# A change to a kernel

A Trainium2 kernel in raw Bass. Each change is traced through the code before it is run; then its result is given, and at the end why.

## The inputs

From the reference program:

~~~python
D_MODEL = 1024
BATCH = 1
SEQ = 256
DEPTH = 2
D_MIX = 2 * D_MODEL
SSD_WIDTH = D_MIX // 2
SSD_HEAD_DIM = 64
SSD_HEADS = SSD_WIDTH // SSD_HEAD_DIM
SSD_GROUPS = 2
SSD_STATE = 64
SSD_CONV = 4
SSD_CHUNK = 128
D_XBC = SSD_WIDTH + 2 * SSD_GROUPS * SSD_STATE
D_SSD_IN = SSD_WIDTH + D_XBC + SSD_HEADS
MLSTM_WIDTH = D_MIX // 4
MLSTM_HEAD_DIM = 128
MLSTM_HEADS = MLSTM_WIDTH // MLSTM_HEAD_DIM
MLSTM_CONV = 4
MLSTM_CHUNK = 128
D_MLSTM_IN = 2 * MLSTM_WIDTH + 2 * MLSTM_HEADS
RWKV_WIDTH = D_MIX // 4
RWKV_HEAD_DIM = 64
RWKV_HEADS = RWKV_WIDTH // RWKV_HEAD_DIM
RWKV_DECAY_RANK = 64
RWKV_AAA_RANK = 64
RWKV_GATE_RANK = 128
D_RWKV_IN = 3 * RWKV_WIDTH + RWKV_DECAY_RANK + RWKV_AAA_RANK + RWKV_GATE_RANK
D_IN = D_SSD_IN + D_MLSTM_IN + D_RWKV_IN
D_FF = 2816
FFN_HALF = 0.5
EPS = 1e-6
RWKV_GN_EPS = 64e-5
_first_inputs = first_inputs
_narrow_inputs = first_inputs
DEPTH_2 = 1
ATTN_WIDTH = D_MODEL // 2
CONV_WIDTH = D_MODEL - ATTN_WIDTH
HEAD_DIM = 64
CONV_K = 3
def setup_inputs(seed=0):
    out = dict(first_inputs(seed))
    for name, value in second_inputs(seed + 1).items():
        if name != "x":
            out[name + "_2"] = value
    return out
def setup_inputs(seed=0):
    import zlib
    import numpy as np
    out = dict(_drawn_inputs(seed))
    spreads = {}
    factors = {}
    for name, (base, spread) in spreads.items():
        noise = np.random.default_rng([zlib.crc32(name.encode()), seed]).standard_normal(out[name].shape)
        drawn = base * np.exp(spread * noise) if base else spread * noise
        out[name] = jnp.asarray(drawn.astype(out[name].dtype))
    for name, factor in factors.items():
        out[name] = (out[name] * factor).astype(out[name].dtype)
    return out
~~~

## The kernel

This version passes the check below. Parts that the changes do not touch are left out, as marked.

~~~python
import collections
from contextlib import ExitStack
import numpy as np
import concourse.bass as bass
from concourse import mybir
F32 = mybir.dt.float32
I32 = mybir.dt.int32
F32R = mybir.dt.float32r
ALU = mybir.AluOpType
ACT = mybir.ActivationFunctionType
AX = mybir.AxisListType
T = 256
# ... lines 13 to 17 left out
SLOT = 2048
NSLOT = 3
# ... lines 20 to 47 left out
CC, CN = columns(CONST_SPEC)
# ... lines 49 to 77 left out
IN_TILES = ([RW0 + 128 * i for i in range(14)] + [ML0 + 128 * i for i in range(4)] + [2048, 2176]
# ... lines 79 to 83 left out
    def up(self, *event):
        self.n += 1
        if event:
            self.at[event] = self.n
        return self.sem, 1
    def on(self, *event):
        return self.sem, self.at[event] if Signal.known else 1
    def last(self):
        return self.sem, self.n
# ... lines 93 to 95 left out
    def wait_ge(self, sem, n):
        return self
    def then_inc(self, sem, n):
        return self
# ... lines 100 to 103 left out
    def activation(self, *a, **k):
        return self
    def tensor_tensor(self, *a, **k):
        return self
    def tensor_scalar(self, *a, **k):
        return self
    def scalar_tensor_tensor(self, *a, **k):
        return self
# ... lines 112 to 125 left out
        self.do, self.passed = engine, {}
    def wait_ge(self, sem, n):
        if n > self.passed.get(id(sem), 0):
            self.passed[id(sem)] = n
            self.do.wait_ge(sem, n)
# ... lines 131 to 133 left out
        before = len(out)
# ... lines 135 to 154 left out
def order_of(steps):
    order = []
    for turn in MIXER_ORDER.split():
        name, _, times = turn.partition("*")
# ... lines 159 to 180 left out
def hybrid_kernel(nc, xin, wst, lp, sp2, cst, out):
    ctx = ExitStack()
    with ctx:
# ... lines 184 to 192 left out
        w_act, w_dve = sig("w_act"), sig("w_dve")
        f_pe, f_act, f_dve, f_pool = sig("f_pe"), sig("f_act"), sig("f_dve"), sig("f_pool")
        p_pe, p_act, p_dve, p_pool = sig("p_pe"), sig("p_act"), sig("p_dve"), sig("p_pool")
        s_pe, s_act, s_dve, s_pool = sig("s_pe"), sig("s_act"), sig("s_dve"), sig("s_pool")
        r_pe, r_act, r_dve, r_pool = sig("r_pe"), sig("r_act"), sig("r_dve"), sig("r_pool")
        l_pe, l_act, l_dve = ([sig(f"l_{n}{j}") for j in range(4)] for n in ("pe", "act", "dve"))
        d_pe, d_act, d_dve, d_pool = sig("d_pe"), sig("d_act"), sig("d_dve"), sig("d_pool")
# ... lines 200 to 211 left out
        with ExitStack() as part_r:
            def sr0(name, shape):
                return part_r.enter_context(nc.sbuf_tensor(name, shape, F32R))
            ringr = sr0("ringr", [128, NSLOT, SLOT])
# ... lines 216 to 223 left out
        ring = sb("ring", [128, NSLOT, SLOT])
# ... lines 225 to 228 left out
        C = sb("C", [128, CC["gs"]])
# ... lines 230 to 233 left out
        SM = sb("SM", [128, 336])
        SQ = sb("SQ", [128, 2, T])
# ... lines 236 to 238 left out
        with ExitStack() as part_a:
            def sa(name, shape, dt=F32):
                return part_a.enter_context(nc.sbuf_tensor(name, shape, dt))
            MS = sa("MS", [128, 2048])
# ... lines 243 to 250 left out
            XE = sa("XE", [128, 2048])
            BIG = sa("BIG", [128, 16 * T])
            COL = sa("COL", [128, 512])
# ... lines 254 to 258 left out
        with ExitStack() as part_d:
# ... lines 260 to 264 left out
            XEr, BIGr, _, XMr, _, XCr = (sr(n, list(q.shape)) for n, q in (
                ("XEr", XE), ("BIGr", BIG), ("skip9", COL), ("XMr", XM), ("skip10", UP), ("XCr", XC)))
        with ExitStack() as part_b:
# ... lines 268 to 274 left out
            with ExitStack() as part_c:
                GT = part_c.enter_context(nc.sbuf_tensor("GT", [128, 2, T], F32))
                FP = part_c.enter_context(nc.sbuf_tensor("FP", [128, 4, T + 2], F32))
                FA = part_c.enter_context(nc.sbuf_tensor("FA", [128, 4, T], F32))
# ... lines 279 to 293 left out
        m0 = C[:, CC["m0"]:CC["m0"] + 128]
# ... lines 295 to 402 left out
        def dve_rsqrt(e, signal, src, n, scale, bias, at, event, floor=False):
# ... lines 404 to 423 left out
        squares = [SQ[:, 0, :], SQ[:, 1, :], FA[:, 0, :], FA[:, 1, :], FA[:, 2, :], FA[:, 3, :], GT[:, 0, :], GT[:, 1, :]]
# ... lines 425 to 630 left out
        def act_ffn(e, f):
            gu, dn, l = ffn_names(f)
            for j in range(NF):
# ... lines 634 to 653 left out
                if f == 4:
# ... lines 655 to 667 left out
                    e.do.activation(HT[:, j % 3, :], b[:, 0:T], ACT.Identity, scale=spc("fw", 88 + j), bias=spc("fb", j)).then_inc(*f_act.up("taken", f, j))
# ... lines 669 to 674 left out
            if f == 3:
                e.wait_ge(*m_dve.on("scales"))
                e.wait_ge(*f_pe.on("gu", f, NF - 1))
                e.do.activation(XQH[:, :, T:T + 2], sh1.unsqueeze(2).to_broadcast([128, KT, 2]), ACT.Copy).then_inc(*m_act.up("sh1"))
            for n in range(KT):
                for h in range(2):
                    if h == 1:
                        src = X2 if f == 4 else X
                        e.wait_ge(*f_dve.on("add", f, n))
                        if f < 4:
                            if f == 1:
                                e.wait_ge(*landed_lp(1))
                            e.do.activation((XQH if f == 3 else XNH)[:, n, 0:T], X[:, n, :], ACT.Copy, scale=next_scale(f, n)).then_inc(*f_act.up("xnh", f, n))
                        if n >= 2:
                            e.wait_ge(*f_pool.on("sum", f, n - 2))
                        e.do.activation(SQ[:, n % 2, :], src[:, n, :], ACT.Square).then_inc(*f_act.up("sq", f, n))
                        if f == 3:
                            if n >= 2:
                                e.wait_ge(*f_pool.on("sum2", n - 2))
                            e.do.activation(FA[:, n % 2, :], X[:, n, :], ACT.Square, scale=spc("fn", n)).then_inc(*f_act.up("sq2", n))
# ... lines 695 to 703 left out
        def act_tanh(e, f, j):
# ... lines 705 to 707 left out
            else:
                e.wait_ge(*f_dve.on("taken", f, j))
                e.do.activation(GT[:, j % 2, :], TT2[:, j % 3, :], ACT.Tanh, scale=0.5).then_inc(*f_act.up("tanh", f, j))
# ... lines 711 to 741 left out
        def dve_ffn(e, f):
# ... lines 743 to 772 left out
            if f == 3:
                e.wait_ge(*m_act.on("sh1"))
                e.do.tensor_tensor(XQL[:, :, T:T + 2], sh1.unsqueeze(2).to_broadcast([128, KT, 2]), XQH[:, :, T:T + 2].bitcast(F32), ALU.subtract).then_inc(*m_dve.up("sh1"))
            for n in range(KT):
                for h in range(2):
                    if h == 1:
# ... lines 779 to 792 left out
                        if f < 4:
                            e.wait_ge(*f_act.on("xnh", f, n))
                            xh, xl = (XQH, XQL) if f == 3 else (XNH, XNL)
                            e.do.scalar_tensor_tensor(xl[:, n, 0:T], X[:, n, :], next_scale(f, n), xh[:, n, 0:T].bitcast(F32),
                                                   ALU.mult, ALU.subtract).then_inc(*f_dve.up("xnl", f, n))
                    q = turn_of(dn, l, ("rows", n, h)) + AHEAD
# ... lines 799 to 801 left out
        def pool_hidden(e, f, j):
            e.wait_ge(*f_act.on("hh", f, j))
            e.do.tensor_tensor(HL[:, j, :], HT[:, j % 3, :], HH[:, j, :].bitcast(F32), ALU.subtract).then_inc(*f_pool.up("hl", f, j))
        def pool_ffn(e, f):
# ... lines 806 to 812 left out
            for n in range(KT):
                e.wait_ge(*f_act.on("sq", f, n))
# ... lines 815 to 826 left out
        def late(i):
# ... lines 828 to 833 left out
        lw, cu, aa, kn = (late(4 * i) for i in range(4))
# ... lines 835 to 858 left out
        def late_slot(l, n):
            return slot_at(place["w_in", l, ("two", EARLY - 3 + n)])
        def late_weights(of, l, u):
            return of[:, late_slot(l, u % 8 // 4), 512 * (u % 4):512 * (u % 4) + 512]
        def late_high(l, u):
            return ringr[:, late_slot(l, 2), 512 * (u % 4):512 * (u % 4) + 512]
        def late_at(step, ahead):
            u = step + ahead - 4 * EARLY
# ... lines 867 to 883 stand in the diff
            if k >= 6:
                e.wait_ge(*p_pe.on("tile", l, 2 * EARLY - 1))
            e.do.activation(xh_late[k], XN[:, k, :], ACT.Copy).then_inc(*p_act.up("xh", l, k))
        def dve_x_low(e, l, k):
            e.wait_ge(*p_act.on("xh", l, k))
            e.wait_ge(*s_pe.on("gates", l))
            e.do.tensor_tensor(XNr[:, k, :], XN[:, k, :], xh_late[k].bitcast(F32), ALU.subtract).then_inc(*p_dve.up("xl", l, k))
        def pe_proj(e, l):
            f = 2 * l
            for i in range(43):
                n, s, b = i // 2, i % 2, tile_bank(i)
                for half in range(2):
# ... lines 896 to 906 left out
                    if i < 40:
                        for kt in range(4 * half, 4 * half + 4):
                            at = slice(kt * 256 + s * 128, kt * 256 + s * 128 + 128)
                            if n < EARLY:
                                if i == 0:
                                    e.wait_ge(*f_dve.on("xnl", f, kt))
# ... lines 913 to 919 stand in the diff
                                at = slice((kt - 4 * half) * 128, (kt - 4 * half) * 128 + 128)
                                wl, wh = late_weights(ringr, l, u)[:, at], late_high(l, u)[:, at]
                                e.do.matmul(b[:, 0:T], wh, xh_late[kt], start=kt == 0, stop=False)
                                e.do.matmul(b[:, 0:T], wh, XNr[:, kt, :], start=False, stop=False)
                                m = e.do.matmul(b[:, 0:T], wl, xh_late[kt], start=False, stop=kt == KT - 1)
                        if i >= 2 * EARLY:
                            m.then_inc(*(p_pe.up("half", l, 2 * (i - 2 * EARLY) + half)))
                            if half:
                                p_pe.at["tile", l, i] = p_pe.n
                        elif half:
                            m.then_inc(*p_pe.up("tile", l, i))
                    if half and i == 0:
                        e.wait_ge(*f_pool.on("sum", f, KT - 2))
                        e.wait_ge(*f_act.on("sq", f, KT - 1))
                        e.wait_ge(*f_dve.on("add", f, 0))
                        pe_rstd_sums(e, p_pe, ("sums", l), bank[0], [(ACC[:, :], SQ[:, 1, :])])
                    if half and i == 2:
                        e.wait_ge(*p_dve.on("rstd", l))
                        e.wait_ge(*f_dve.on("add", f, 1))
                        pe_rows(e, p_pe, ("rows", l), bank[1], row)
                    yield
        def act_proj(e, l):
            for i in range(43):
                act_late_high(e, l, late_at(2 * i, 3))
                yield
                act_late_high(e, l, late_at(2 * i + 1, 3))
                if split_at(i):
                    act_high(e, turn_of("w_in", l, ("two", i // 2)) + AHEAD)
                if i == 2:
                    e.wait_ge(*p_pe.on("rows", l))
# ... lines 950 to 962 left out
                if is_conv(i) or is_gate(i):
                    e.wait_ge(*p_pe.on("tile", l, i))
                if is_conv(i):
# ... lines 966 to 972 left out
                    e.do.activation(conved(channel(i)), tile_bank(i)[:, 0:T], ACT.Identity, scale=lpc(wn, 3 * nt + wb), bias=lpc(bn, wb)).then_inc(
                        *p_act.up("first", l, i))
                if is_gate(i):
                    e.do.activation(Y[:, gate(i), :], tile_bank(i)[:, 0:T], ACT.Copy, scale=0.5).then_inc(*p_act.up())
                    e.wait_ge(*p_dve.on("fourth" if i < 31 else "second", l, i - 3))
                    e.do.activation(TT2[:, i % 3, :], tile_bank(i)[:, 0:T], ACT.Tanh, scale=0.5).then_inc(*p_act.up("first", l, i))
                yield
        def act_own(e, l, i):
            e.wait_ge(*p_dve.on("first", l, i))
            e.do.activation(us[:, i, :], UP[:, i % 3, 1:T + 1], ACT.Copy, scale=own[:, i:i + 1]).then_inc(*p_act.up("own", l, i))
        def dve_first(e, l, i):
            e.wait_ge(*p_pe.on("tile", l, i))
# ... lines 985 to 1008 left out
        def dve_start(e, l):
# ... lines 1010 to 1014 left out
            for i in range(3):
                e.do.memset(RW[64:128, i * T:i * T + T], 0.0).then_inc(*p_dve.up())
            e.do.tensor_scalar(own, LP[:, LC["mu"]:LC["mu"] + 14], -1.0, 1.0, ALU.mult, ALU.add).then_inc(*p_dve.up())
            e.do.tensor_scalar(LP[:, LC["sw"]:LC["sn"]], LP[:, LC["sw"]:LC["sn"]], 0.5, None, ALU.mult).then_inc(*p_dve.up("start", l))
# ... lines 1019 to 1025 stand in the diff
                if i == 0:
                    e.wait_ge(*p_pe.on("sums", l))
                    dve_rsqrt(e, p_dve, bank[0][:, 0:2], 2, 1.0 / D, EPS, 0, ("rstd", l))
                if i == 1:
                    dve_first(e, l, 0)
# ... lines 1031 to 1044 left out
                if i == 13:
                    e.wait_ge(*p_pe.on("tile", l, 13))
                    e.do.memset(XP[:, :, 0:3], 0.0).then_inc(*p_dve.up("xpads", l))
                if 9 <= i < 12:
                    dve_x_low(e, l, 2 * i - 18)
                    dve_x_low(e, l, 2 * i - 17)
# ... lines 1051 to 1057 stand in the diff
        up = UP[:, :, :].rearrange("p n t -> p (n t)")
        mq, mk, kt0, qw = up[:, 0:256], up[:, 256:512], up[:, 512:640], up[:, 640:768]
        ww, wi, emt = ML[:, 0:256], ML[:, 256:384], ML[:, 384:640]
        cT, den, vw, vt_ = ML[:, 640:768], ML[:, 768:1024], ML[:, 1024:1152], ML[:, 1152:1408]
        w0c, nst = (ML[:, 1408 + i:1409 + i] for i in range(2))
        wT, vt = (q.rearrange("p (c n) -> p c n", c=2) for q in (ww, vt_))
        hs = XC[:, 8:12, :]
        def colv(c, i):
            return COL[:, c * 192 + i * 64:c * 192 + i * 64 + 64]
        def pe_scan(e, l):
# ... lines 1068 to 1078 left out
            e.wait_ge(*s_act.on("li", l))
            e.do.matmul(b[0:64, T:2 * T], ident[0:64, 4:68], li, start=True, stop=True).then_inc(*s_pe.up("li", l))
            for _ in range(6):
                yield
            e.wait_ge(*s_dve.on("rows", l))
# ... lines 1084 to 1088 left out
            e.do.matmul(b[:, 384:448], cum[:, 127:128].to_broadcast([64, 128]), ident[0:64, 0:64], start=True, stop=True)
            e.do.matmul(b[:, 448:512], mst[p64, :].to_broadcast([64, 128]), ident[0:64, 0:64], start=True, stop=True).then_inc(
                *s_pe.up("cols", l))
            yield
            for h in range(4):
# ... lines 1094 to 1096 left out
                e.wait_ge(*(s_act.on("num", l, h - 1) if h else s_act.on("cols", l)))
# ... lines 1098 to 1100 left out
                e.wait_ge(*s_act.on("qk", l, h))
# ... lines 1102 to 1105 left out
                sel = ident[:, 32 + h:33 + h].to_broadcast([128, 128])
                e.wait_ge(*s_act.on("kv", l, h))
                e.do.matmul(b[:, 0:T], sel, nmm2, start=True, stop=True)
                e.do.matmul(b[:, T:2 * T], sel, ex2, start=True, stop=True).then_inc(*s_pe.up("rows", l, h))
# ... lines 1110 to 1122 left out
                e.wait_ge(*s_act.on("state", l, h))
# ... lines 1124 to 1128 left out
                e.do.matmul(b[:, 384:512], nst.to_broadcast([128, 128]), qw, start=False, stop=True).then_inc(*s_pe.up("out", l, h))
# ... lines 1130 to 1132 left out
            e.wait_ge(*s_act.on("sq", l))
# ... lines 1134 to 1140 left out
            for i in range(2):
                e.wait_ge(*(s_dve.on("normed", l, 1) if i else s_dve.on("rstd", l)))
                pe_rows(e, s_pe, ("rstd rows", l, i), b, SM[:, 112 + 4 * i:116 + 4 * i])
                yield
            yield
        def act_scan(e, l):
# ... lines 1147 to 1149 left out
            e.do.activation(li, b[0:64, 0:T], ACT.Copy).then_inc(*s_act.up("li", l))
            e.do.activation(ab, z, ACT.Abs).then_inc(*s_act.up())
            e.wait_ge(*s_act.last())
            e.do.activation(ex, ab, ACT.Exp, scale=-1.0).then_inc(*s_act.up())
            e.do.activation(rate[p64, :], lpc("al", 0, p64), ACT.Exp).then_inc(*s_act.up("ex", l))
            yield
# ... lines 1156 to 1162 stand in the diff
                if h == 0:
                    e.wait_ge(*p_dve.on("second", l, 13))
                    e.wait_ge(*p_pe.on("tile", l, 13))
                e.do.activation(mq, b[:, 0:T], ACT.Copy).then_inc(*s_act.up())
                e.do.activation(mk, b[:, T:2 * T], ACT.Copy, scale=float(128 ** -0.5)).then_inc(*s_act.up("qk", l, h))
                yield
                e.wait_ge(*s_pe.on("kv", l, h))
                e.do.activation(kt0, b[:, 0:128], ACT.Copy, scale=float(128 ** -0.5)).then_inc(*s_act.up())
                e.do.activation(vt, b[:, 128:384].rearrange("p (c n) -> p c n", c=2), ACT.Copy).then_inc(*s_act.up("kv", l, h))
                yield
                yield
                e.wait_ge(*s_pe.on("rows", l, h))
                if h:
                    e.wait_ge(*s_dve.on("h", l, h - 1))
                e.do.activation(wi, b[:, 128:256], ACT.Exp, bias=COL[:, 480 + h:481 + h]).then_inc(*s_act.up())
                e.do.activation(emt, b[:, T:2 * T], ACT.Exp).then_inc(*s_act.up("wi", l, h))
                yield
                e.wait_ge(*s_dve.on("wt", l, h))
                e.do.activation(ww, ww, ACT.Exp).then_inc(*s_act.up("ww", l, h))
# ... lines 1182 to 1184 left out
                e.do.activation(cT, b[:, 0:128], ACT.Copy).then_inc(*s_act.up())
                e.do.activation(nst, b[:, 128:129], ACT.Copy).then_inc(*s_act.up("state", l, h))
                yield
                e.wait_ge(*s_pe.on("out", l, h))
                e.do.activation(den, b[:, 256:512], ACT.Abs).then_inc(*s_act.up("den", l, h))
                e.do.activation(conved(10 + h), b[:, 0:256], ACT.Copy).then_inc(*s_act.up("num", l, h))
# ... lines 1191 to 1193 left out
            e.do.activation(hs, Y[:, 8:12, :], ACT.Square).then_inc(*s_act.up("sq", l))
# ... lines 1195 to 1198 left out
            for h in range(4):
                e.wait_ge(*s_dve.on("normed", l, h))
                e.do.activation(XCr[:, 8 + h, :], Y[:, 8 + h, :], ACT.Copy).then_inc(*s_act.up("yh", l, 8 + h))
# ... lines 1202 to 1204 left out
        def dve_scan(e, l):
# ... lines 1206 to 1210 left out
            e.wait_ge(*s_act.on("ex", l))
# ... lines 1212 to 1241 left out
            e.do.scalar_tensor_tensor(gr, b[0:64, T:2 * T], lpc("ib", 0, p64), cum, ALU.add, ALU.subtract).then_inc(*s_dve.up())
# ... lines 1243 to 1252 left out
            e.do.tensor_tensor(ex, nmm, cum, ALU.subtract).then_inc(*s_dve.up("rows", l))
            yield
            yield
            for h in range(4):
# ... lines 1257 to 1261 left out
                e.wait_ge(*s_act.on("wi", l, h))
                for c in range(2):
                    e.do.scalar_tensor_tensor(wT[:, c, :], b[:, c * 128:c * 128 + 128], colv(c, 2)[:, 32 + h:33 + h], m0, ALU.add,
# ... lines 1265 to 1267 left out
                e.wait_ge(*s_act.on("ww", l, h))
# ... lines 1269 to 1289 left out
            for h in range(4):
                o = Y[:, 8 + h, :]
                e.wait_ge(*s_pe.on("rstd rows", l, h // 2))
# ... lines 1293 to 1295 left out
            for h in (1, 3):
                dve_y_low(e, s_act, s_dve, l, 8 + h)
            yield
        def dve_head(e, l, h):
            e.wait_ge(*s_act.on("den", l, h))
# ... lines 1301 to 1304 left out
            e.wait_ge(*s_act.on("num", l, h))
# ... lines 1306 to 1312 left out
        def dve_y_low(e, high, signal, l, k):
            yh, yl = y_parts(k)
            e.wait_ge(*high.on("yh", l, k))
            e.do.tensor_tensor(yl, Y[:, k, :], yh.bitcast(F32), ALU.subtract).then_inc(*signal.up("yl", l, k))
        def pool_y_low(e, high, signal, l, k):
            yh, yl = y_parts(k)
            e.wait_ge(*high.on("yh", l, k))
            e.do.tensor_tensor(yl, Y[:, k, :], yh.bitcast(F32), ALU.subtract).then_inc(*signal.up("yl", l, k))
        def y_on(l, k):
            dve, pool = (d_dve, d_pool) if k < 8 else (s_dve, s_pool) if k < 12 else (r_dve, r_pool)
            return (dve if k % 2 else pool).on("yl", l, k)
        def pool_scan(e, l):
            for _ in range(49):
                yield
            for h in (0, 2):
                pool_y_low(e, s_act, s_pool, l, 8 + h)
# ... lines 1329 to 1486 left out
        half = (slice(0, 64), slice(64, 128))
# ... lines 1488 to 1630 left out
        def act_duo(e, l, d):
            a, b = 2 * d, 2 * d + 1
            def take(j, src, dst, wait, event, scale=1.0):
                e.wait_ge(*l_pe[j].on(*wait))
                e.do.activation(dst, src, ACT.Copy, scale=scale).then_inc(*l_act[j].up(*event))
# ... lines 1636 to 1644 left out
            for j in (a, b):
                take(j, bank[2 + j].rearrange("p (a n) -> p a n", a=2), vkb[:, :, j, :], ("rows", l), ("rows", l))
# ... lines 1647 to 1663 left out
        def dve_duo(e, l, d):
            a, b = 2 * d, 2 * d + 1
            gb, XX, XT, X1, L, Wb, Lm, SA, RH, STs = ({j: lane_views(j)[i] for j in (a, b)} for i in range(10))
            lt4 = lt0.unsqueeze(1).to_broadcast([128, 4, 64])
# ... lines 1668 to 1671 left out
            e.do.tensor_tensor(c4(XT[b]), eye4, c4(XT[b]), ALU.subtract).then_inc(*l_dve[b].up())
# ... lines 1673 to 1676 left out
            e.do.tensor_tensor(c4(X1[a]), eye4, c4(Wb[a]), ALU.subtract).then_inc(*l_dve[a].up())
# ... lines 1678 to 1683 left out
            e.do.tensor_tensor(c4(XT[a]), eye4, c4(XT[a]), ALU.subtract).then_inc(*l_dve[a].up("X", l, 0))
            e.wait_ge(*l_dve[b].last())
            e.do.tensor_tensor(c4(X1[b]), eye4, c4(Wb[b]), ALU.subtract).then_inc(*l_dve[b].up("X", l, 0))
            yield
            for lev in range(1, 6):
# ... lines 1689 to 1694 left out
                for j in (a, b):
                    e.wait_ge(*l_pe[j].on("B", l, lev))
                    e.do.tensor_tensor(XX[j][:, 0:w], XX[j][:, 0:w], bank[2 + j][:, 0:w], ALU.subtract).then_inc(*l_dve[j].up("X", l, lev))
                yield
            yield
            masks = K64[:, 7:9, :].unsqueeze(2).to_broadcast([128, 2, 4, 64])
# ... lines 1701 to 1705 left out
            for j in (a, b):
                e.wait_ge(*l_pe[j].on("G", l, 1))
                e.do.tensor_tensor(gb[j][:, 2, :, :], c4(bank[2 + j][:, 0:256]), K64[:, 8, :].unsqueeze(1).to_broadcast([128, 4, 64]), ALU.mult).then_inc(
# ... lines 1709 to 1732 left out
        def pe_fin(e, l):
# ... lines 1734 to 1738 left out
            for j in range(4):
                e.wait_ge(*r_act.on("squares", l, j))
# ... lines 1741 to 1754 left out
        def act_fin(e, l):
            for j in range(4):
                e.wait_ge(*r_pe.on("cen", l, j))
                e.do.activation(fsq[:, j * T:j * T + T], bank[2 + j][:, 0:T], ACT.Square).then_inc(*r_act.up("squares", l, j))
# ... lines 1759 to 1765 left out
        def dve_fin(e, l):
            for j in range(4):
                e.wait_ge(*r_act.on("squares", l, j))
# ... lines 1769 to 1775 left out
            e.do.tensor_copy(frx.rearrange("p (n d) -> p n d", d=64), rn.unsqueeze(2).to_broadcast([128, 16, 64])).then_inc(*r_dve.up("heads rx", l))
# ... lines 1777 to 1786 left out
        def pool_fin(e, l):
            for _ in range(3):
# ... lines 1789 to 1792 left out
        cb = MS[:, 0:512].rearrange("p (n l) -> p n l", n=4)
        bt, dte, S0 = SM[:, 192:320], SM[:, 320:336], MS[:, 512:1024]
        m4s = [MS[:, 1024:1536], MS[:, 1536:2048]]
        xd, xe = XE[:, 0:1024], XE[:, 1024:2048]
        ces = [xe[:, 512 * g:512 * g + 512].rearrange("p (h l) -> p h l", h=4) for g in range(2)]
        Bf, Cf = BC[:, 0, :], BC[:, 1, :]
        def pe_ssd(e, l):
# ... lines 1800 to 1803 left out
            e.wait_ge(*f_dve.on("add", 2 * l, 7))
            for g in range(2):
                for c in range(2):
                    s, pg, o = c * 128, slice(64 * g, 64 * g + 64), (2 * c + g) * 128
                    if g > c:
# ... lines 1809 to 1815 stand in the diff
                s = c * 128
                for hf in range(2):
                    if hf:
                        e.wait_ge(*d_dve.on("xd", l, c, 0))
                    else:
                        e.wait_ge(*(d_dve.on("mix", l, 0, 3) if c else d_act.on("bt", l)))
# ... lines 1822 to 1825 left out
                    m.then_inc(*d_pe.up("xt", l, c, hf))
                    yield
                if c == 0:
                    yield
                    e.wait_ge(*d_dve.on("xe", l))
                    for g in range(2):
                        m = e.do.matmul(b[64 * g:64 * g + 64, :], bt[:, 64 * g:64 * g + 64], xe[:, 512 * g:512 * g + 512], start=True, stop=True)
                    m.then_inc(*d_pe.up("S0", l))
                    yield
                for i in range(4):
                    if i:
                        e.wait_ge(*d_dve.on("mix", l, c, i - 1))
                    else:
                        e.wait_ge(*(d_dve.on("xd", l, 1, 1) if c else d_act.on("S0", l)))
                    for n in range(4):
                        h = 8 * (n // 2) + 2 * i + n % 2
                        m = e.do.matmul(b[:, n * 128:n * 128 + 128], ident[:, h:h + 1].to_broadcast([128, 128]), cum2[:, s:s + 128],
                                        start=True, stop=True)
                    m.then_inc(*d_pe.up("rows", l, c, i))
                    yield
                    e.wait_ge(*d_dve.on("m4", l, c, i))
                    m4 = m4s[i % 2]
                    for g in range(2):
                        o = [b[64 * hh:64 * hh + 64, g * 128:g * 128 + 128] for hh in range(2)]
                        for hh in range(2):
                            h, n = 8 * g + 2 * i + hh, 2 * g + hh
                            m = e.do.matmul(o[hh], xd[:, h * 64:h * 64 + 64], m4[:, n * 128:n * 128 + 128], start=True, stop=c == 0)
                        if c:
                            for hh in range(2):
                                at = (2 * i + hh) * 64
                                m = e.do.matmul(o[hh], S0[:, at:at + 64], ces[g][:, 2 * (i % 2) + hh, :], start=False, stop=True)
                    m.then_inc(*d_pe.up("mix", l, c, i))
                    yield
# ... lines 1859 to 1865 stand in the diff
            for _ in range(3):
                yield
            e.wait_ge(*d_dve.on("rstd", l))
            pe_rows(e, d_pe, ("rstd rows", l), b, SM[:, 132:136])
            for _ in range(5):
# ... lines 1871 to 1879 stand in the diff
            e.wait_ge(*d_dve.on("dte", l))
            e.do.activation(dte, dte, ACT.Exp).then_inc(*d_act.up("dte", l))
            yield
            for c in range(2):
                yield
                yield
                if c == 0:
                    yield
                    e.wait_ge(*d_pe.on("S0", l))
                    e.do.activation(S0, b[:, :], ACT.Copy).then_inc(*d_act.up("S0", l))
# ... lines 1890 to 1897 stand in the diff
                            e.do.activation(ces[g][pg, n:n + 2, :], b[pg, 256 * g:256 * g + 256].rearrange("p (h l) -> p h l", h=2), ACT.Exp).then_inc(
                                *d_act.up("ce", l, i))
                    yield
                    yield
            for g in range(2):
                if g:
                    yield
                e.wait_ge(*d_dve.on("gated", l, g))
                e.do.activation((xd, xe)[g].rearrange("p (n t) -> p n t", t=T), Y[:, 4 * g:4 * g + 4, :], ACT.Square).then_inc(*d_act.up("sq", l, g))
            for _ in range(5):
                yield
            for k in range(8):
                e.wait_ge(*d_dve.on("normed", l, k))
                e.do.activation(y_parts(k)[0], Y[:, k, :], ACT.Copy).then_inc(*d_act.up("yh", l, k))
                if k % 2:
                    yield
# ... lines 1914 to 1923 stand in the diff
                for hf in range(2):
                    e.wait_ge(*d_pe.on("xt", l, c, hf))
                    e.do.tensor_tensor(xd[:, 512 * hf:512 * hf + 512].rearrange("p (h d) -> p h d", h=8), b[:, :].rearrange("p (h d) -> p h d", h=8),
                                       colv(c, 1)[:, 8 * hf:8 * hf + 8].unsqueeze(2).to_broadcast([128, 8, 64]), ALU.mult).then_inc(
                                           *d_dve.up("xd", l, c, hf))
                    yield
                if c == 0:
                    e.wait_ge(*d_act.on("dte", l))
                    e.wait_ge(*d_dve.last())
                    e.do.tensor_tensor(xe.rearrange("p (h d) -> p h d", h=16), xd.rearrange("p (h d) -> p h d", h=16),
                                       dte.unsqueeze(2).to_broadcast([128, 16, 64]), ALU.mult).then_inc(*d_dve.up("xe", l))
                    yield
                    e.wait_ge(*d_pe.on("S0", l))
                    e.do.memset(xe[64:128, 0:512], 0.0).then_inc(*d_dve.up())
                    e.do.memset(xe[0:64, 512:1024], 0.0).then_inc(*d_dve.up("zeros", l))
# ... lines 1939 to 1953 stand in the diff
                            pg, n = slice(64 * g, 64 * g + 64), 2 * (i % 2)
                            ce = ces[g][pg, n:n + 2, :]
                            e.do.tensor_tensor(ce, ce, Cf[pg, 128:256].unsqueeze(1).to_broadcast([64, 2, 128]), ALU.mult).then_inc(*d_dve.up("m4", l, c, i))
                    yield
                    e.wait_ge(*d_pe.on("mix", l, c, i))
                    for g in range(2):
                        o = XC[:, 4 * g + i, s:s + 128]
                        e.do.scalar_tensor_tensor(o, o, lpc("sd", 4 * g + i), b[:, g * 128:g * 128 + 128], ALU.mult, ALU.add).then_inc(
                            *d_dve.up("mix", l, c, i))
                    yield
            e.wait_ge(*p_dve.on("second", l, 39))
            e.wait_ge(*d_dve.last())
# ... lines 1966 to 1973 stand in the diff
            yield
            for k in range(8):
                e.wait_ge(*d_pe.on("rstd rows", l))
                e.do.scalar_tensor_tensor(Y[:, k, :], Y[:, k, :], lpc("sn", k), b[:, k // 4 * T:k // 4 * T + T], ALU.mult, ALU.mult).then_inc(
                    *d_dve.up("normed", l, k))
                if k % 2:
                    if k >= 5:
                        dve_y_low(e, d_act, d_dve, l, k - 4)
                    yield
            for k in (5, 7):
                dve_y_low(e, d_act, d_dve, l, k)
            yield
# ... lines 1986 to 1997 stand in the diff
                pool_y_low(e, d_act, d_pool, l, k)
            yield
        def out_turn(l, n):
            return turn_of("w_out", l, ("deep", n))
        def act_ahead(e, l):
            e.wait_ge(*d_pe.on("mix", l, 1, 3))
            e.wait_ge(*d_dve.on("mix", l, 1, 3))
            act_high(e, out_turn(l, 0), free=True)
            for _ in range(5):
# ... lines 2007 to 2011 left out
            for _ in range(3):
                yield
        def dve_ahead(e, l):
# ... lines 2015 to 2020 left out
            for _ in range(4):
# ... lines 2022 to 2053 left out
        def pe_out(e, l):
            for n in range(KT):
                if n >= 2:
                    e.wait_ge(*low_on(out_turn(l, n)))
                    e.wait_ge(*(r_dve.on("y", l, n - 2) if n < 6 else s_dve.on("normed", l, 3) if n == 6 else d_dve.on("normed", l, 7)))
                pe_out_part(e, l, n, 12 if n < 2 else 0, 16)
        def act_out(e, l):
            for n in range(KT):
                e.wait_ge(*o_dve.on("add", l, n))
                e.do.activation(XNH[:, n, 0:T], X[:, n, :], ACT.Copy, scale=lpc("n2", n)).then_inc(*o_act.up("xnh", l, n))
                if n >= 2:
                    e.wait_ge(*o_pool.on("sum", l, n - 2))
                e.do.activation(SQ[:, n % 2, :], X[:, n, :], ACT.Square).then_inc(*o_act.up("sq", l, n))
# ... lines 2067 to 2070 left out
        def dve_out(e, l):
            for n in range(KT):
                e.wait_ge(*o_pe.on(l, n))
                e.do.tensor_tensor(X[:, n, :], bank[n][:, 0:T], X[:, n, :], ALU.add).then_inc(*o_dve.up("add", l, n))
                e.wait_ge(*o_act.on("xnh", l, n))
                e.do.scalar_tensor_tensor(XNL[:, n, 0:T], X[:, n, :], lpc("n2", n), XNH[:, n, 0:T].bitcast(F32), ALU.mult, ALU.subtract).then_inc(
# ... lines 2077 to 2081 left out
        def pool_out(e, l):
            for n in range(KT):
                e.wait_ge(*o_act.on("sq", l, n))
# ... lines 2085 to 2092 left out
        def act_condition(e):
            e.wait_ge(*m_dve.on("c"))
            e.do.activation(MOD[:, 48:56], MOD[:, 56:64], ACT.Tanh, scale=0.5).then_inc(*m_act.up("tanh"))
# ... lines 2096 to 2116 left out
        def pe_project2(e):
            for i in range(24):
# ... lines 2119 to 2122 left out
                e.wait_ge(*(f_dve.on("add", 3, i) if i < 4 else q_act.on("tile", i - 2 if i >= 6 else i - 4)))
# ... lines 2124 to 2134 left out
                if i == 0:
                    e.wait_ge(*f_pool.on("sum", 3, KT - 2))
                    e.wait_ge(*f_act.on("sq", 3, KT - 1))
# ... lines 2138 to 2141 left out
                if i == 2:
                    e.wait_ge(*b_dve.on("rstd"))
                    e.wait_ge(*f_dve.on("add", 3, 7))
                    pe_rows(e, b_pe, ("rows",), bank[7], SM[:, 156:160])
# ... lines 2146 to 2152 left out
        def act_project2(e):
            for i in range(24):
                n, d, j, b = tile2(i)
                yield
                if i == 2:
                    e.wait_ge(*b_pe.on("rows"))
# ... lines 2159 to 2174 left out
        def act_bias2(e, i):
# ... lines 2176 to 2178 left out
            bias = SM[:, 168 + i % 2:169 + i % 2]
            e.do.activation(bias, b[:, T:T + 1], ACT.Copy, scale=f).then_inc(*q_act.up())
            e.wait_ge(*q_act.last())
            e.do.activation(o[:, j, :], o[:, j, :], ACT.Identity, bias=bias).then_inc(*q_act.up("tile", i))
# ... lines 2183 to 2309 left out
        def pe_norm2(e, i):
            b, sq = bank[6 + i], norm_squares(i)
# ... lines 2312 to 2638 left out
        def _(engine):
            tensor(Issue(engine))
        @blk.scalar
        def _(engine):
            scalar(Issue(engine))
        @blk.vector
        def _(engine):
            vector(Issue(engine))
        @blk.gpsimd
        def _(engine):
            gpsimd(Issue(engine))
        @blk.sync
        def _(engine):
# ... lines 2652 to 2655 left out
def lay_weights(w):
    plan = blocks()
    out = np.zeros((len(plan), 128, SLOT), np.float32)
    for i, (name, l, what) in enumerate(plan):
        a = w[name][l]
        kind = what[0]
        rows = a.reshape(-1, 128, a.shape[1])
# ... lines 2663 to 2670 left out
        else:
            n = what[1]
            if name == "w_in":
                cols = [IN_TILES[2 * n], IN_TILES[2 * n + 1]]
            else:
                cols = [256 * n, 256 * n + 128]
# ... lines 2677 to 2766 left out
~~~

## The check

Each version is built for the chip and then run in the instruction-level simulator with its race detector on. The run must end, and the outputs must be finite and agree with the reference within bounds. A version can fail by a data race, a semaphore race, a deadlock, NaN or inf, wrong values, a read of memory that it has not written, or a refusal by the build. The simulator fills memory that was never written with NaN and refuses most reads of bytes that still belong to an earlier tile. The race detector takes semaphore waits and drains, with what follows from them, as order. Queue order serves between TensorE's matmuls and transposes, except in the row-tile case below; on another engine it does not order a compute instruction's write after an earlier compute instruction's read, whatever the distance. It also counts as data races, when nothing orders them, two engines on one PSUM bank and 32-partition quadrant, reads included; two matmuls from different row tiles of one tiling mode into one bank and quadrant; and two Pool instructions in which different Q7 cores both read or both write the same 16 partitions, the cores being counted from each operand's start partition. A wait on an engine's compute instruction covers its earlier compute instructions. Most reads of SBUF or PSUM bytes last written under another tensor's name are refused, padding included.

## Change 1, to the kernel above

~~~diff
--- before.py
+++ after.py
@@ -867,17 +867,23 @@
             if u < 4:
                 return u // 2 + 3 if u in (-6, -4, -2, 0) else None
             return u if u < 52 else None
+        def late_pair_at(step):
+            u = late_at(step, 2)
+            return u - 1 if u in (1, 3) else u if u is not None and u >= 4 else None
         def act_late_high(e, l, u):
             if u is None:
                 return
             e.wait_ge(*(p_pe.on("half", l, u - 4) if u >= 4 else freed(place["w_in", l, ("two", EARLY - 1)])))
             e.wait_ge(s_late[u % 8], 16 * (u // 8 + 1 + (l * (7 if u % 8 < 4 else 6))))
             e.do.activation(late_high(l, u), late_weights(ring, l, u), ACT.Copy).then_inc(*w_act.up("late high", l, u))
+        def late_tile(of, l, u):
+            return of[:, late_slot(l, u % 8 // 4), 512 * (u % 4):512 * (u % 4) + 1024]
         def dve_late_low(e, l, u):
-            if u is None:
+            if u is None or u % 2:
                 return
-            e.wait_ge(*w_act.on("late high", l, u))
-            e.do.tensor_tensor(late_weights(ringr, l, u), late_weights(ring, l, u), late_high(l, u).bitcast(F32), ALU.subtract).then_inc(
+            e.wait_ge(*w_act.on("late high", l, u + 1))
+            high = ringr[:, late_slot(l, 2), 512 * (u % 4):512 * (u % 4) + 1024]
+            e.do.tensor_tensor(late_tile(ringr, l, u), late_tile(ring, l, u), high.bitcast(F32), ALU.subtract).then_inc(
                 *w_dve.up("late low", l, u))
         def act_x_high(e, l, k):
             e.wait_ge(*p_dve.on("normed", l, k // 4 * 4))
@@ -913,7 +919,7 @@
                                 m = three(e, b[:, 0:T], turn_of("w_in", l, ("two", n)), at, XNH[:, kt, 0:T], XNL[:, kt, 0:T], kt == 0, kt == KT - 1)
                             else:
                                 u = 2 * (i - 2 * EARLY) + half
-                                e.wait_ge(*w_dve.on("late low", l, u))
+                                e.wait_ge(*w_dve.on("late low", l, u - half))
                                 if i == 2 * EARLY:
                                     e.wait_ge(*p_act.on("xh", l, kt))
                                     e.wait_ge(*p_dve.on("xl", l, kt))
@@ -1019,7 +1025,7 @@
             e.wait_ge(*p_dve.last())
         def dve_proj(e, l):
             for i in range(43):
-                dve_late_low(e, l, late_at(2 * i, 2))
+                dve_late_low(e, l, late_pair_at(2 * i))
                 yield
                 if split_at(i):
                     dve_low(e, turn_of("w_in", l, ("two", i // 2)) + AHEAD)
@@ -1051,7 +1057,7 @@
                 if i == 13:
                     dve_x_low(e, l, 6)
                     dve_x_low(e, l, 7)
-                dve_late_low(e, l, late_at(2 * i + 1, 2))
+                dve_late_low(e, l, late_pair_at(2 * i + 1))
                 yield
         cum, ex, nmm, z, ab, sft, li, gr = (RW[0:64, i * T:i * T + T] for i in range(8))
         cum2, ex2, nmm2 = (RW[:, i * T:i * T + T] for i in range(3))
@@ -1156,7 +1162,10 @@
             for _ in range(7):
                 yield
             e.wait_ge(*s_pe.on("cols", l))
-            e.do.activation(COL[:, :], b[:, :], ACT.Copy).then_inc(*s_act.up("cols", l))
+            e.do.activation(COL[:, :], b[:, :], ACT.Copy).then_inc(*s_act.up())
+            e.wait_ge(*s_act.last())
+            negative = COL[:, 0:384].rearrange("p (c n) -> p c n", c=2)[:, :, 0:16]
+            e.do.activation(negative, negative, ACT.Copy, scale=-1.0).then_inc(*s_act.up("cols", l))
             yield
             for h in range(4):
                 e.wait_ge(*s_pe.on("qk", l, h))
@@ -1809,7 +1818,7 @@
                         e.wait_ge(*d_pe.last())
                     e.do.matmul(b[:, o:o + 128], Bf[pg, s:s + 128], Cf[pg, s:s + 128], start=True, stop=True).then_inc(*d_pe.up("cb", l))
             yield
-            e.wait_ge(*d_act.on("cb", l))
+            e.wait_ge(*d_dve.on("cb", l))
             e.do.transpose(b[:, 0:128], Bf[:, 0:128], ident).then_inc(*d_pe.up("bt", l))
             yield
             for c in range(2):
@@ -1859,7 +1868,7 @@
             for _ in range(3):
                 yield
             for g in range(2):
-                e.wait_ge(*d_pool.on("squares", l, g))
+                e.wait_ge(*d_dve.on("squares", l, g))
                 for c in range(2):
                     m = e.do.matmul(b[:, 2 * g + c:2 * g + c + 1], (xd, xe)[g][:, 128 * c:128 * c + 128], ones[:, 0:1], start=True, stop=True)
             m.then_inc(*d_pe.up("sums", l))
@@ -1871,9 +1880,6 @@
                 yield
         def act_ssd(e, l):
             b = bank[7]
-            e.wait_ge(*d_pe.on("cb", l))
-            e.wait_ge(*p_pe.on("tile", l, 13))
-            e.do.activation(MS[:, 0:512], b[:, :], ACT.Copy).then_inc(*d_act.up("cb", l))
             yield
             e.wait_ge(*d_pe.on("bt", l))
             e.do.activation(bt, b[:, 0:128], ACT.Copy).then_inc(*d_act.up("bt", l))
@@ -1890,8 +1896,11 @@
                     yield
                 for i in range(4):
                     m4 = m4s[i % 2]
-                    e.wait_ge(*d_dve.on("rows", l, c, i))
-                    e.do.activation(m4, m4, ACT.Exp).then_inc(*d_act.up("m4", l, c, i))
+                    e.wait_ge(*d_pe.on("rows", l, c, i))
+                    for n in range(4):
+                        h = 8 * (n // 2) + 2 * i + n % 2
+                        e.do.activation(m4[:, n * 128:n * 128 + 128], b[:, n * 128:n * 128 + 128], ACT.Exp, bias=colv(c, 0)[:, h:h + 1]).then_inc(
+                            *d_act.up("m4", l, c, i))
                     if c:
                         for g in range(2):
                             pg, n = slice(64 * g, 64 * g + 64), 2 * (i % 2)
@@ -1914,10 +1923,13 @@
             yield
         def dve_ssd(e, l):
             b = bank[7]
+            e.wait_ge(*d_pe.on("cb", l))
+            e.wait_ge(*p_pe.on("tile", l, 13))
+            e.do.scalar_tensor_tensor(cb, m0.unsqueeze(1).to_broadcast([128, 4, 128]), 0.0, b.rearrange("p (n l) -> p n l", n=4), ALU.is_ge,
+                                      ALU.mult).then_inc(*d_dve.up("cb", l))
             yield
             e.wait_ge(*s_act.on("cols", l))
-            e.wait_ge(*p_pe.on("tile", l, 13))
-            e.do.tensor_tensor(dte, COL[:, 384:400], colv(0, 0)[:, 0:16], ALU.subtract).then_inc(*d_dve.up("dte", l))
+            e.do.tensor_tensor(dte, COL[:, 384:400], colv(0, 0)[:, 0:16], ALU.add).then_inc(*d_dve.up("dte", l))
             yield
             for c in range(2):
                 s = c * 128
@@ -1939,15 +1951,11 @@
                     yield
                 for i in range(4):
                     m4 = m4s[i % 2]
-                    e.wait_ge(*d_pe.on("rows", l, c, i))
-                    for n in range(4):
-                        h = 8 * (n // 2) + 2 * i + n % 2
-                        e.do.scalar_tensor_tensor(m4[:, n * 128:n * 128 + 128], b[:, n * 128:n * 128 + 128], colv(c, 0)[:, h:h + 1], m0,
-                                                  ALU.subtract, ALU.min).then_inc(*d_dve.up("rows", l, c, i))
                     e.wait_ge(*d_act.on("m4", l, c, i))
-                    m4 = m4.rearrange("p (g h l) -> p g h l", g=2, h=2)
-                    e.do.tensor_tensor(m4, m4, cb[:, 2 * c:2 * c + 2, :].unsqueeze(2).to_broadcast([128, 2, 2, 128]), ALU.mult).then_inc(
-                        *d_dve.up("m4", l, c, i))
+                    for g in range(2):
+                        m2h = m4[:, 256 * g:256 * g + 256].rearrange("p (h l) -> p h l", h=2)
+                        e.do.scalar_tensor_tensor(m2h, m2h, 1.0, cb[:, 2 * c + g, :].unsqueeze(1).to_broadcast([128, 2, 128]), ALU.min,
+                                                  ALU.mult).then_inc(*d_dve.up("m4", l, c, i))
                     if c:
                         e.wait_ge(*d_act.on("ce", l, i))
                         for g in range(2):
@@ -1966,8 +1974,15 @@
             for g in range(2):
                 yo = Y[:, 4 * g:4 * g + 4, :]
                 e.do.tensor_tensor(yo, yo, XC[:, 4 * g:4 * g + 4, :], ALU.mult).then_inc(*d_dve.up("gated", l, g))
-            for _ in range(4):
-                yield
+            yield
+            for g in range(2):
+                q = (xd, xe)[g]
+                e.wait_ge(*d_act.on("sq", l, g))
+                e.do.tensor_tensor(q[:, 0:512], q[:, 0:512], q[:, 512:1024], ALU.add).then_inc(*d_dve.up())
+                e.wait_ge(*d_dve.last())
+                e.do.tensor_tensor(q[:, 0:256], q[:, 0:256], q[:, 256:512], ALU.add).then_inc(*d_dve.up("squares", l, g))
+                yield
+            yield
             e.wait_ge(*d_pe.on("sums", l))
             dve_rsqrt(e, d_dve, b[:, 0:4], 4, 1.0 / 512, EPS, 128, ("rstd", l))
             yield
@@ -1986,12 +2001,6 @@
         def pool_ssd(e, l):
             for _ in range(25):
                 yield
-            for g in range(2):
-                q = (xd, xe)[g]
-                e.wait_ge(*d_act.on("sq", l, g))
-                e.do.tensor_tensor(q[:, 0:512], q[:, 0:512], q[:, 512:1024], ALU.add).then_inc(*d_pool.up())
-                e.wait_ge(*d_pool.last())
-                e.do.tensor_tensor(q[:, 0:256], q[:, 0:256], q[:, 256:512], ALU.add).then_inc(*d_pool.up("squares", l, g))
             for _ in range(9):
                 yield
             for k in (0, 2, 4, 6):
~~~

### Trace

1. The hunks, in order.
- H1: `late_pair_at`, `late_tile`; `dve_late_low` works on even u, 1024 columns, and waits on "late high" u+1. Touches `ringr`, `ring`, `w_act`, `w_dve`.
- H2: `pe_proj` waits on "late low" `u - half`.
- H3, H4: `dve_proj` calls `late_pair_at`.
- H5: `act_scan` negates `COL` columns 0:16 and 192:208; "cols" moves to that instruction.
- H6, H7: `pe_ssd` waits on `d_dve` for "cb" and "squares".
- H8: the `cb` copy and its two waits leave `act_ssd`.
- H9: `act_ssd` computes `m4 = Exp(b + bias)` from bank 7.
- H10: `dve_ssd` writes masked `cb` into `MS[:, 0:512]`; `dte` uses add.
- H11: `m4` becomes `min(m4, 1) * cb`.
- H12, H13: the square sums move from Pool to VectorE.

2. Pair schedule (H1, H3, H4). Let s = step − 4·EARLY. `late_at(step, 2)` has u = s+2 and returns 0, 1, 2, 3 at s = −8, −6, −4, −2, None at s = 0, 1, then s+2 for s = 2..49. `late_pair_at` gives None at −8, pair 0 at −6, None at −4, pair 2 at −2, then 4 at s=2, 6 at s=4, up to 50 at s=48. Odd values return early. Pairs 0..50 are all issued, and `u - half` is always even, so every waited key exists.

3. Can the wait on high u+1 deadlock? ScalarE uses ahead 3: highs 0..3 at s = −9, −7, −5, −3, and high u ≥ 4 at s = u−3. Pair 0 (s=−6) needs high 1 (s=−7). Pair 2 (s=−2) needs high 3 (s=−3). Pair 4 (s=2) needs high 5, also s=2, at the head of the trip on both engines. High 5 waits on "half" 1, the second half of tile 2·EARLY, which needs only pair 0. In general pair u at s=u−2 needs "half" u−3, from the previous tile, and TensorE needs pair u at s=u. Last: pair 50 needs high 51 (s=48, u<52), which needs "half" 47. Every wait points backwards.

4. Addresses and overwrite order. For even u, u%4 is 0 or 2, so columns are 0:1024 or 1024:2048, inside SLOT. `u % 8 // 4` is equal for u and u+1, so one slot holds both. The DMA waits on `s_late[u % 8]` and `s_late[(u+1) % 8]` were passed by ScalarE before highs u and u+1, and the wait on high u+1 covers both. High u+4 overwrites the high region after "half" u, and high u+5 after "half" u+1. Both follow the pair's completion through H2. The refill waits for these slots are left out; no printed change removes one.

5. Negation (H5). The copy into `COL` is separated from the in-place negation by `e.wait_ge(*s_act.last())`. Columns are c·192 + 0:16, which is `colv(c, 0)[:, 0:16]`; h = 8·(n//2)+2i+n%2 runs from 0 to 15 (i=3, n=3 gives 15). `dte` = `COL[:, 384:400]` + (−x) equals the old subtraction. The printed mLSTM readers use `colv(c, 2)[:, 32 + h]` and `COL[:, 480 + h]`, which are untouched. Other readers of `colv(c, 0)` may stand in left-out lines. ScalarE's new bias read is ordered by "rows", behind "xd" and VectorE's wait on "cols".

6. `cb` on VectorE (H6, H8, H10). Both removed waits reappear: "cb" from `d_pe` and tile 13 before writing `MS`. One SBUF input and one PSUM input, each with two free dimensions, is within the one-PSUM-input rule. The transpose into bank 7 waits on `d_dve` "cb", so ScalarE's `bt` read of bank 7 follows VectorE's. The later read of `cb` by VectorE follows through "bt", "xt" and "rows". `m0` served as the `min` bound, so `is_ge 0.0` gives a 1/0 mask, provided open entries are ≥ 0; its values are left out.

7. `m4` ordering (H9, H11). ScalarE writes `m4s[i % 2]` after "rows" (c,i), which TensorE issues after `d_dve` "mix" (c,i−1). That follows TensorE's mix i−2 reading the same buffer and VectorE's earlier write to it. At i=0 the chain passes through "S0" or "xd". All four increments overwrite `at`, so VectorE waits for the last. Bank 7 readers: for c=0 TensorE's mix waits on `d_dve` "m4", behind all four Exps. For c=1 the last "m4" increment follows the wait on "ce", so ScalarE's `ces` reads finish first. VectorE no longer reads bank 7 there. `ces` writes come after "zeros" and after the previous reader through "rows". No conflict remains.

8. Square sums (H7, H12, H13). VectorE waits on "sq" g, and `d_dve.last()` separates the dependent adds. ScalarE's "sq" waits on "gated", issued earlier on VectorE. The yields are 1+2+1 = 4, as before. Both SBUF inputs start at partition 0. "sums" still precedes the reuse of bank 7.

9. Values of the new Exp. Before, `min(b - col, m0)` clamped the exponent ahead of Exp. Now the clamp comes afterwards. `b[p, n*128 + t]` is `cum2[h, s+t]` and the bias is −cum at position p. With cumulative log decay falling along the chunk, masked entries t < p have a positive exponent, up to the whole decay over 127 steps. Does it pass ln(FLT_MAX) ≈ 88.7? That needs a mean rate·dt above about 0.7 per step for one of 16 heads, in either layer or chunk. `rate` is `Exp` of "al". The draws of "al" and the dt bias are left out. With a Mamba-style rate up to 16, dt above 0.045 suffices, and the projected input adds to dt. Overflow in some head is therefore likely, though not provable from the printed lines.

10. Fate of an overflow. `ALU.min` with 1.0 maps +inf to 1, and the masked `cb` is 0 there, giving 0 rather than NaN. Open entries have exponent ≤ 0 up to rounding, so `min` barely changes them. The outputs would be right if the intermediate is tolerated. The Exp instruction itself, however, writes a non-finite value into `m4`, and the listed failure includes inf "on the way". What Exp returns for a finite input above 88.7, inf or a saturated value, the Trainium skill does not say: its page "ScalarE: Activation LUTs" states only that +Inf maps to +Inf and that out-of-range inputs are clamped.

11. Weighing. Steps 2 to 8 close every ordering question on printed waits. The riskiest new access, the pair read of high u+1, is closed by `w_act.on("late high", l, u + 1)`. The one open fault is numeric: the unclamped Exp in step 9, met at layer 0, chunk 0, on every schedule if the decay is large enough. It depends on unseen input ranges and on whether the transient inf is counted. The forecast is that inf appears in `m4` and is reported, with a pass as the next most likely result.

Verdict before the run: it produces NaN or inf (chance of passing: 42 in 100).

### Result

The version produced NaN or inf.

~~~text
NonfiniteError: dt.float32@banks_set+3584:[[4096, 128], [1, 128]]_acted has 1181 nonfinite elements, 7.208251953125%
~~~

## Trying a fix

Step 9 found this. Offset 3584 = 7·512 names bank 7, n = 0; 1181 of 128·128 elements is 7.208%. ScalarE must clamp before `Exp`: min(x, 0) = −Relu(−x). Relu needs bias +cum, so the `COL` negation and `dte`'s add go.

~~~diff
--- before.py
+++ after.py
@@ -1163,8 +1163,5 @@
                 yield
             e.wait_ge(*s_pe.on("cols", l))
-            e.do.activation(COL[:, :], b[:, :], ACT.Copy).then_inc(*s_act.up())
-            e.wait_ge(*s_act.last())
-            negative = COL[:, 0:384].rearrange("p (c n) -> p c n", c=2)[:, :, 0:16]
-            e.do.activation(negative, negative, ACT.Copy, scale=-1.0).then_inc(*s_act.up("cols", l))
+            e.do.activation(COL[:, :], b[:, :], ACT.Copy).then_inc(*s_act.up("cols", l))
             yield
             for h in range(4):
@@ -1900,6 +1897,8 @@
                     for n in range(4):
                         h = 8 * (n // 2) + 2 * i + n % 2
-                        e.do.activation(m4[:, n * 128:n * 128 + 128], b[:, n * 128:n * 128 + 128], ACT.Exp, bias=colv(c, 0)[:, h:h + 1]).then_inc(
-                            *d_act.up("m4", l, c, i))
+                        e.do.activation(m4[:, n * 128:n * 128 + 128], b[:, n * 128:n * 128 + 128], ACT.Relu, scale=-1.0,
+                                        bias=colv(c, 0)[:, h:h + 1]).then_inc(*d_act.up())
+                    e.wait_ge(*d_act.last())
+                    e.do.activation(m4, m4, ACT.Exp, scale=-1.0).then_inc(*d_act.up("m4", l, c, i))
                     if c:
                         for g in range(2):
@@ -1930,5 +1929,5 @@
             yield
             e.wait_ge(*s_act.on("cols", l))
-            e.do.tensor_tensor(dte, COL[:, 384:400], colv(0, 0)[:, 0:16], ALU.add).then_inc(*d_dve.up("dte", l))
+            e.do.tensor_tensor(dte, COL[:, 384:400], colv(0, 0)[:, 0:16], ALU.subtract).then_inc(*d_dve.up("dte", l))
             yield
             for c in range(2):
~~~

Relu gives max(cum − b, 0), so `Exp` with scale −1 sees nothing above 0 and returns at most 1; masked entries are then zeroed by `cb`. The wait on `d_act.last()` orders the in-place `Exp` after all four Relus, and "m4" still covers every bank 7 read. Remaining risks are a first use of `ACT.Relu` among the printed lines and a later fault that the overflow hid; both weigh little. Chance of passing: 85 in 100.

The patched version passed the check.

The run confirms that the exponent is bounded in time, with no second fault; the patched version was not run on a chip. The patch cures the overflow. It gives up the `COL` negation and adds a wait and a fifth activation; `ALU.min` with 1.0 is now redundant. "ScalarE must clamp" is too strong: VectorE could. "m4" does not cover "every bank 7 read": for c=1 the `ces` reads follow it, covered by "ce".

## Why change 1 failed

The deciding rule comes from the message: the activation's own result is tested for finiteness, so a clamp that comes later does not count. Before the change, `ALU.subtract, ALU.min` against `m0` bounded these entries ahead of `ACT.Exp`.

By the code, likely only the checker objects: `min` turns an inf or a huge value into 1, and the masked `cb` zeroes it (not run).

The trace in hindsight. Steps 9 and 10 decided it and hold there: the clamp follows Exp, so masked entries can overflow, and the transient value is reported. Step 10 quotes "on the way", which the printed check does not say: it lists "NaN or inf" and asks for finite outputs. Its "states only" is too narrow as well: the same page of the Trainium skill says that exp overflows for large positive inputs. Step 11 says that printed waits close every ordering question, although step 4 had left the refill waits open and step 5 possible unseen readers.

Step 9 rested on a guess about the unprinted decay draws, and step 6 on the unprinted values of `m0`. Step 11's "layer 0, chunk 0" is not confirmed: the message names neither a layer nor a chunk. The result settles that the decay is large enough, that the simulator's Exp returns a non-finite value, and that an intermediate one counts.

To carry over. When a change moves a mask or clamp from before an `Exp` to after it, bound the exponent over the masked entries too, against about 88.7 for fp32. The checker tests the activation's own output, even where a later `min` would discard it.
